# A change to a kernel

A Trainium2 kernel in raw Bass for eight cores. Each change is traced through the code before it is run; then its result is given, and at the end why.

## The inputs

From the reference program:

~~~python
D_MODEL = 1024
BATCH = 1
SEQ = 1024
DEPTH = 1
N_MEM = 256
MLSTM_HEADS = 4
MLSTM_HEAD_DIM = D_MODEL // 8
SB_HEADS = 4
SB_HEAD_DIM = D_MODEL // 16
MEM_HEADS = 4
MEM_HEAD_DIM = D_MODEL // 16
D_MLSTM = MLSTM_HEADS * MLSTM_HEAD_DIM
D_SB = SB_HEADS * SB_HEAD_DIM
D_MEMX = MEM_HEADS * MEM_HEAD_DIM
D_MIX = D_MLSTM + D_SB + D_MEMX
CONV_WIDTH = 4
CHUNK = 128
Q_BLOCK = 128
EPS = 1e-6
SPLIT_SIZES = (D_MLSTM,) * 5 + (MLSTM_HEADS, MLSTM_HEADS) + (D_SB,) * 4 + (D_MEMX,) * 2
D_IN = sum(SPLIT_SIZES)
kernel_name = "hybrid_mlstm_stickbreak_memxattn_layer"
_drawn_inputs = setup_inputs
def setup_inputs(seed: int = 0) -> dict:
    key = jax.random.key(seed)
    ks = jax.random.split(key, 16)
    f32 = jnp.float32
    nrm = lambda k, s: jax.random.normal(k, s, f32)
    return {
        "x": nrm(ks[0], (BATCH, SEQ, D_MODEL)),
        "mem": nrm(ks[1], (BATCH, N_MEM, D_MODEL)),
        "g_pre": 1.0 + 0.05 * nrm(ks[2], (D_MODEL,)),
        "w_in": nrm(ks[3], (D_MODEL, D_IN)) * D_MODEL ** -0.5,
        "conv_w": nrm(ks[4], (CONV_WIDTH, 2 * D_MLSTM)) * CONV_WIDTH ** -0.5,
        "conv_b": 0.01 * nrm(ks[5], (2 * D_MLSTM,)),
        "i_bias": 0.1 * nrm(ks[6], (MLSTM_HEADS,)),
        "f_bias": jnp.linspace(3.0, 6.0, MLSTM_HEADS, dtype=f32) + 0.1 * nrm(ks[7], (MLSTM_HEADS,)),
        "g_mlstm_head": 1.0 + 0.05 * nrm(ks[8], (D_MLSTM,)),
        "g_sb_head": 1.0 + 0.05 * nrm(ks[9], (D_SB,)),
        "g_mem_head": 1.0 + 0.05 * nrm(ks[10], (D_MEMX,)),
        "g_mem": 1.0 + 0.05 * nrm(ks[11], (D_MODEL,)),
        "w_mem_kv": nrm(ks[12], (D_MODEL, 2 * D_MEMX)) * D_MODEL ** -0.5,
        "w_out": nrm(ks[13], (D_MIX, D_MODEL)) * D_MIX ** -0.5,
        "g_post": 1.0 + 0.05 * nrm(ks[14], (D_MODEL,)),
    }
def setup_inputs(seed=0):
    import zlib
    import numpy as np
    out = dict(_drawn_inputs(seed))
    spreads = {}
    factors = {'conv_b': 21.575,
     'i_bias': 200.0,
     'g_mlstm_head': 15.199,
     'g_sb_head': 4.649,
     'g_mem_head': 4.639,
     'g_mem': 3.259}
    for name, (base, spread) in spreads.items():
        noise = np.random.default_rng([zlib.crc32(name.encode()), seed]).standard_normal(out[name].shape)
        drawn = base * np.exp(spread * noise) if base else spread * noise
        out[name] = __import__('jax').numpy.asarray(drawn.astype(out[name].dtype))
    for name, factor in factors.items():
        out[name] = (out[name] * factor).astype(out[name].dtype)
    return out
~~~

## The kernel

This version passes the check below. Parts that the changes do not touch are left out, as marked.

~~~python
from contextlib import ExitStack
import concourse.bass as bass
from concourse import mybir
ALU = mybir.AluOpType
ACT = mybir.ActivationFunctionType
AX_X = mybir.AxisListType.X
F32 = mybir.dt.float32
F32R = mybir.dt.float32r
BF16 = mybir.dt.bfloat16
NCORES = 8
P = 128
S = 1024
D = 1024
KT = D // P
NT = S // P
OWN = NT - 1
PRIOR = S - P
HALF = 512
NM = 256
H = 4
DH = 128
DA = 64
CW = 4
VW = DH + 1
HALO = 4
NQ = P + HALO
EPS = 1e-6
NEG = -1e30
# ... lines 29 to 35 stand in the diff
SLOT_OF = {"mem_k": 0, "mem_v": 1, "k_s": 2, "v_s": 3, "q_s": 0, "q_c": 1, "k_m0": 2, "q_m0": 3, "z_s": 0, "z_c": 1,
           "q_m1": 2, "k_m1": 3, "v_m0": 0, "v_m1": 1, "o_m0": 2, "o_m1": 3, "z_m0": 2, "z_m1": 3, "out3": 0}
PANELS = list(SLOT_OF)
PANEL_NO = {name: n for n, name in enumerate(PANELS)}
IN_SLOT = {name: [m for m in PANELS[:n + 1] if SLOT_OF[m] == SLOT_OF[name]] for n, name in enumerate(PANELS)}
PANEL_COL = {"k_s": C_KS, "q_s": C_QS, "v_s": C_VS, "q_c": C_QC, "k_m0": C_KM, "k_m1": C_KM + PW,
             "q_m0": C_QM, "q_m1": C_QM + PW, "z_s": C_ZS, "z_c": C_ZC, "v_m0": C_VM, "v_m1": C_VM + PW,
             "o_m0": C_OM, "o_m1": C_OM + PW, "z_m0": C_ZM, "z_m1": C_ZM + PW}
LAST_USE = {"mem_k": "mem_k1", "mem_v": "mem_v1", "k_s": "k_s11", "v_s": "v_s7", "q_s": "q_sc", "q_c": "q_sc",
# ... lines 45 to 47 left out
SPLIT_IN_PARTS = ("mem_k", "mem_v")
BANK = {"mem_k0": 4, "mem_k1": 5, "mem_v0": 2, "mem_v1": 3, "k_s00": 0, "k_s01": 1, "k_s10": 2, "k_s11": 3}
BANK |= {f"v_s{t}": t % 4 for t in range(NT)}
BANK |= {"q_sc": 2, "k_m00": 0, "k_m01": 1, "k_m10": 2, "k_m11": 3, "q_m0": 0, "q_m1": 1, "z_sc": 2, "q_m2": 3,
         "q_m3": 2, "k_m20": 0, "k_m21": 1, "k_m30": 2, "k_m31": 3, f"v_m{OWN}": 1,
         "o_m": 0}
BANK |= {f"v_m{t}": (2 + t) % 4 for t in range(OWN)}
BANK |= {"z_m": 1, "out0": 2, "out1": 3, "out2": 0}
GROUPS = list(BANK)
G = {name: n for n, name in enumerate(GROUPS)}
BANKS = 6
WARM_UP = 6
LOW = 2 * KT
WEIGHTS_STAY = [(0, i, k) for k in range(KT) for i in range(2)] + [(1, 0, k) for k in range(KT)]
# ... lines 62 to 69 stand in the diff
        at = {"next": -(-nc.sbuf_base // 64) * 64}
        size = {F32: 4, F32R: 4, BF16: 2}
        def region(nbytes):
            base = at["next"]
            at["next"] = base + -(-nbytes // 64) * 64
            assert at["next"] <= nc.sbuf_top, (at["next"], nc.sbuf_top)
            return {"at": base, "end": at["next"], "base": base}
        def place(reg, name, shape, dt=F32):
            n = size[dt]
            for d in shape[1:]:
                n *= d
            t = nc.alloc_sbuf_tensor_at(name, shape, dt, offset=reg["at"])
            reg["at"] += -(-n // 64) * 64
            assert reg["at"] <= reg["end"], name
            return t
        def again(reg, skip=0):
            return {"at": reg["base"] + skip, "end": reg["end"]}
        SLOT = KT * (PW + GW) * 4
        r_ht = region(2 * KT * S * 4)
        r_wh, r_wl = region(SLOTS * SLOT), region(SLOTS * SLOT)
        r_k = region(KT // 2 * S * 4)
        r_b = region(20 * 1024)
        r_v = region(NT * H * VW * 4)
        r_c = {"at": at["next"], "end": nc.sbuf_top}
        ht = place(r_ht, "ht", [P, 2, KT, S], F32R)
        x_raw = place(again(r_ht, KT * S * 4), "x_raw", [P, KT, S])
        whi = place(r_wh, "whi", [P, SLOTS, KT, PW + GW], F32R)
        wraw = place(again(r_wl), "wraw", [P, SLOTS, KT, PW + GW])
        wlo = place(again(r_wl), "wlo", [P, SLOTS, KT, PW + GW], F32R)
# ... lines 99 to 106 left out
        m_raw = place(again(r_b, KT * NM * 4), "m_raw", [P, KT, NM])
# ... lines 108 to 118 left out
        out_raw = [place(q, f"out_raw{i}", [P, KT, PW]) for i in range(2)]
        q2 = dict(q)
        g_row = place(q, "g_row", [P, D])
# ... lines 122 to 133 left out
        r_q["end"] = r_c["at"]
        o_sig = place(again(r_q), "o_sig", [P, H * P])
        r_kv = dict(r_c, base=r_c["at"])
        k_c = place(r_c, "k_c", [P, 2, NM])
        v_c = place(r_c, "v_c", [P, 2, H * DA])
        r_kv["end"] = r_c["at"]
        kw = place(again(r_kv), "kw", [P, 2, H, P])
        dm = place(r_c, "dm", [P, H, P])
        r_n = dict(r_c, base=r_c["at"])
        cst = place(r_c, "cst", [P, H, VW])
        ns = place(r_c, "ns", [P, H, VW])
        r_n["end"] = r_c["at"]
        q = again(r_n)
# ... lines 147 to 149 left out
        q_in = place(q, "q_in", [P, 2, NQ])
        r_os = dict(r_c, base=r_c["at"])
        os_ = place(r_c, "os", [P, 2 * H, DA])
        r_os["end"] = r_c["at"]
        q_twice = place(again(r_os), "q_twice", [P, H, 2, DA])
        r_gate = dict(r_c, base=r_c["at"])
# ... lines 156 to 170 stand in the diff
        r_sq = dict(r_c, base=r_c["at"])
        sq = place(r_c, "sq", [P, H * P])
        r_sq["end"] = r_c["at"]
        qs_lo = place(again(r_sq), "qs_lo", [P, H, P], F32R)
        ident = place(r_c, "ident", [P, P])
# ... lines 176 to 178 left out
        pt = place(r_c, "pt", [P, N_PT])
        la = place(r_c, "la", [P, NT, H])
        mm = place(r_c, "mm", [P, 2, H])
        cols = place(r_c, "cols", [P, NT + 2, H])
        lf_behind = cols[:, 0:OWN, :]
        epsc = place(r_c, "epsc", [P, 1])
        onec = place(r_c, "onec", [P, 1])
        ssx = place(r_c, "ssx", [P, NT + 2])
        rsx = place(r_c, "rsx", [P, NT + 2])
# ... lines 188 to 191 left out
        r8, ss8, u8, l8, cf8 = (place(r_c, name, [P, 2 * H]) for name in ("r8", "ss8", "u8", "l8", "cf8"))
        den, r4, ss4, u4, l4, cf4 = (place(r_c, n, [P, H]) for n in ("den", "r4", "ss4", "u4", "l4", "cf4"))
        sso = place(r_c, "sso", [P, 4])
        ms01 = place(r_c, "ms01", [P, 1])
        rso = place(r_c, "rso", [P, 1])
# ... lines 197 to 212 stand in the diff
            "mk_hi", "mk_lo", "mv_hi", "mv_lo", "hi_done", "lo_done"))
        kc_copied, ks_copied, kc_scaled, ks_scaled, ks_high, ks_lowed = (sem(n) for n in (
            "kc_copied", "ks_copied", "kc_scaled", "ks_scaled", "ks_high", "ks_lowed"))
        ks_moved = [sem(f"ks_moved{h}") for h in range(H)]
        qt_ready, qt_done, q_ready, q_low = sem("qt_ready"), sem("qt_done"), sem("q_ready"), sem("q_low")
        w_hi, w_lo, w_lo_dve = sem("w_hi"), sem("w_lo"), sem("w_lo_dve")
        gw_hi, gw_lo = sem("gw_hi"), sem("gw_lo")
        out_hi, out_lo = sem("out_hi"), sem("out_lo")
        pj_done = sem("pj_done")
        bank_free = [sem(f"bank_free{b}") for b in range(BANKS)]
        fabs_ready, fsoft, lf_ready, sums_done, gm_ready, gmt_done, mrow_ready = (sem(n) for n in (
            "fabs_ready", "fsoft", "lf_ready", "sums_done", "gm_ready", "gmt_done", "mrow_ready"))
        ct_done, cols_log, cols_ready, dm_masked, d_ready = (sem(n) for n in (
            "ct_done", "cols_log", "cols_ready", "dm_masked", "d_ready"))
        mem_scores_done, mx_ready, p_ready = sem("mem_scores_done"), sem("mx_ready"), sem("p_ready")
        p_turned, pct_ready, mem_sums_done, mem_sums_ready = (sem(n) for n in (
            "p_turned", "pct_ready", "mem_sums_done", "mem_sums_ready"))
        z_done, k_ready, b_ready, a_ready, t_done, t_copied, av_done, os_ready = (sem(n) for n in (
            "z_done", "k_ready", "b_ready", "a_ready", "t_done", "t_copied", "av_done", "os_ready"))
        cv_scaled, cv_first, cv_sum, cv_sig, cv_out = (sem(n) for n in (
            "cv_scaled", "cv_first", "cv_sum", "cv_sig", "cv_out"))
        zsc_sig, zsc_gate, g_sc, sc_ms, sc_rs, y_sc = (sem(n) for n in (
            "zsc_sig", "zsc_gate", "g_sc", "sc_ms", "sc_rs", "y_sc"))
        ones_set, v_ready, kt_done, kw_ready, kv_done = (sem(n) for n in (
            "ones_set", "v_ready", "kt_done", "kw_ready", "kv_done"))
        st_done, sd_ready, n_done, ns_first, cst_ready, inter_done = (sem(n) for n in (
            "st_done", "sd_ready", "n_done", "ns_first", "cst_ready", "inter_done"))
        m_ms, m_rs, o_ready, og_ready, z_sig, y_m = (sem(n) for n in (
            "m_ms", "m_rs", "o_ready", "og_ready", "z_sig", "y_m"))
        yt_done, yt_high, yt_low = sem("yt_done"), sem("yt_high"), sem("yt_low")
        out_squared, rso_ready, res_ready = sem("out_squared"), sem("rso_ready"), sem("res_ready")
        self_act, self_dve, self_pool = sem("self_act"), sem("self_dve"), sem("self_pool")
# ... lines 245 to 251 left out
        CONV = [("k", 0), ("k", 1)] + [("q", m) for m in range(H)] + [("k", 2), ("k", 3)]
        TAPS = [0, 2, 3, 4, 5, 1, 6, 7]
        def released(name):
            if name[:3] in ("k_m", "q_m"):
                return cv_scaled, CONV.index((name[0], int(name[3]))) + 1
            before = [n for n in GROUPS[:G[name] + 1] if BANK[n] == BANK[name] and n[:3] not in ("k_m", "q_m")]
            return bank_free[BANK[name]], len(before)
        def conv_tile(kind, a):
            if kind == "k":
                return k_m[:, H - 1, :] if a == 2 else conv_in[:, :], 0, k_m[:, a, :], H + a
            return q_in[:, a % 2, :], HALO, q_m[:, a, :], a
        def head_part(t, h):
            return t[DA * (h % 2):DA * (h % 2) + DA]
        def stacked(h):
            return k_stack[:, h, :] if h < H - 1 else k_stack3[:, :]
# ... lines 267 to 305 stand in the diff
            sp.dma_start(xr[:, :, :], x3[:, 0:4, :]).then_inc(s_x[0], 16)
            sp.dma_start(mraw[:, :, :], mem3).then_inc(s_mem, 16)
# ... lines 308 to 316 stand in the diff
                             ).then_inc(ks_moved[h], 16)
            for name in PANELS[4:PANEL_NO["q_m1"]]:
                panel(name)
            for h in range(H):
                low_keys(h)
# ... lines 322 to 338 stand in the diff
            sp.dma_start(gpost[:, :], bass.AP(g_post.tensor, 0, [[0, P], [1, D]])).then_inc(s_end, 16)
            for half in range(2):
                sp.wait_ge(res_ready, half + 1)
                cs = slice(HALF * half, HALF * half + HALF)
                sp.dma_start(out[:, cs], result[:, cs]).then_inc(s_result, 16)
            sp.wait_ge(s_result, 32)
        @block.gpsimd
        def _(pool):
            chain = Chain(pool, self_pool)
            chain(pool.memset(ident[:, :], 0.0))
            pool.affine_select(out=ident[:, :], in_=ident[:, :], compare_op=ALU.not_equal, fill=1.0, base=0,
                               pattern=[[-1, P]], channel_multiplier=1).then_inc(ident_ready, 1)
# ... lines 351 to 364 left out
            pool.affine_select(out=maskb[:, :], in_=maskb[:, :], compare_op=ALU.is_gt, fill=NEG, base=0,
                               pattern=[[-1, P]], channel_multiplier=1)
            pool.affine_select(out=maskd[:, :], in_=maskd[:, :], compare_op=ALU.is_ge, fill=NEG, base=0,
                               pattern=[[1, P]], channel_multiplier=-1).then_inc(consts_ready, 1)
            def low(name):
                n = PANEL_NO[name]
                pool.wait_ge(w_hi, n + 1 - len(SPLIT_IN_PARTS))
                w = wlo[:, SLOT_OF[name], :, 0:PW]
                pool.tensor_tensor(w, wraw[:, SLOT_OF[name], :, 0:PW], whi[:, SLOT_OF[name], :, 0:PW].bitcast(F32),
                                   ALU.subtract).then_inc(w_lo, 1)
# ... lines 375 to 381 stand in the diff
                    if name not in LOW_ON_DVE:
                        low(name)
            lows("k_s", "q_c")
            pool.wait_ge(factors_ready, 1)
            pool.wait_ge(bc_ready, 2)
            pool.wait_ge(kc_copied, 4)
            pool.tensor_tensor(k_c[:, :, :], k_c[:, :, :], rm_bc[:, :].unsqueeze(1).broadcast_to([P, 2, NM]), ALU.mult)
            pool.tensor_tensor(v_c[:, :, :], v_c[:, :, :], rsx[:, NT:NT + 2].unsqueeze(2).broadcast_to([P, 2, H * DA]),
                               ALU.mult).then_inc(kc_scaled, 1)
            lows("k_m0", "k_m0")
            pool.wait_ge(ks_copied, 4)
            pool.tensor_tensor(k_s[:, :, :], k_s[:, :, :], rs_bc[:, :].unsqueeze(1).broadcast_to([P, 2, S]), ALU.mult
# ... lines 394 to 400 stand in the diff
            lows("z_m0", "z_m1")
            for i in range(3):
                pool.wait_ge(out_hi, i + 1)
                cs = slice(PW * i, PW * i + PW)
                raw = out_raw[i][:, :, :] if i < 2 else x_raw[:, :, cs]
                pool.tensor_tensor(ht[:, 1, :, cs], raw, ht[:, 0, :, cs].bitcast(F32), ALU.subtract).then_inc(out_lo, 1)
            pool.wait_ge(w_hi, PANEL_NO["out3"] + 1 - len(SPLIT_IN_PARTS))
            slot = SLOT_OF["out3"]
            pool.tensor_tensor(wlo[:, slot, :, 0:PW], out_raw[0][:, :, :], whi[:, slot, :, 0:PW].bitcast(F32),
                               ALU.subtract).then_inc(w_lo, 1)
        @block.tensor
        def _(pe):
            htp, wp, mtp = (ht[:, 0], ht[:, 1]), (whi, wlo), (mt[:, 0], mt[:, 1])
            def wait_high(name):
                pe.wait_ge(w_hi, PANEL_NO[name] + 1 - len(SPLIT_IN_PARTS))
            def wait_low(name):
                if name in SPLIT_IN_PARTS:
                    return
                if name in LOW_ON_DVE:
                    pe.wait_ge(w_lo_dve, LOW_ON_DVE.index(name) + 1)
# ... lines 421 to 435 left out
            def features(name, panel, a, tok, first=0, end=3 * KT, src=htp):
# ... lines 437 to 440 left out
                b, slot = BANK[name], SLOT_OF[panel]
# ... lines 442 to 446 left out
            def tokens(name, panel, t, first=0, end=3 * KT):
                if first == 0:
                    open_group(name)
                n, src = (PW, mtp) if panel == "mem_v" else (PW + GW, htp)
                b, slot = BANK[name], SLOT_OF[panel]
                last = product(bank(b, n), lambda i, k: src[i][:, k, P * t:P * t + P],
                               lambda j, k: wp[j][:, slot, k, 0:n], WEIGHTS_MOVE, (panel,), first, end)
# ... lines 454 to 456 left out
            def tokens_pair(name, panel, t, first=0, end=3 * KT):
                if first == 0:
                    open_group(name)
                    wait_high(PANELS[PANEL_NO[panel] + 1])
                b, slot = BANK[name], SLOT_OF[panel]
                last = product(bank(b).rearrange("p (a n) -> p a n", a=2),
                               lambda i, k: htp[i][:, k, P * t:P * t + P],
                               lambda j, k: wp[j][:, slot:slot + 2, k, 0:PW], WEIGHTS_MOVE,
                               (panel, PANELS[PANEL_NO[panel] + 1]), first, end)
                if end == 3 * KT:
# ... lines 467 to 474 stand in the diff
                pe.wait_ge(mk_hi, k // 2 + 1)
# ... lines 476 to 483 stand in the diff
            for t in range(2):
                pe.wait_ge(mv_hi, 1)
                tokens(f"mem_v{t}", "mem_v", t, 0, KT)
                pe.wait_ge(mv_hi, 2)
                tokens(f"mem_v{t}", "mem_v", t, KT, LOW)
                pe.wait_ge(mv_lo, 1)
                tokens(f"mem_v{t}", "mem_v", t, LOW, LOW + KT // 2)
                pe.wait_ge(mv_lo, 2)
                tokens(f"mem_v{t}", "mem_v", t, LOW + KT // 2)
            for half in range(2):
                tok = slice(HALF * half, HALF * half + HALF)
                for k in range(KT):
                    pe.wait_ge(lo_done, KT * (half + 1) + k + 1)
                    for a in range(2):
                        features(f"k_s{half}{a}", "k_s", a, tok, 2 * k, 2 * k + 2)
                for a in range(2):
                    features(f"k_s{half}{a}", "k_s", a, tok, LOW)
            own = slice(PRIOR, S)
            wait_high("v_s")
            pe.wait_ge(gw_hi, 1)
            pe.wait_ge(gw_lo, 1)
            for t in range(NT):
# ... lines 506 to 525 left out
            pe.transpose(bank(7, P, P, H), la[:, OWN, :], ident[:, :]).then_inc(gmt_done, 1)
# ... lines 527 to 563 left out
            def sb_scores(h):
# ... lines 565 to 576 left out
                pe.matmul(bank(5, P, HALF - P), identb[:, :], maskb[:, :], start=False, stop=True).then_inc(z_done, 1)
            def sb_turn(h, part):
                pe.wait_ge(a_ready, h + 1)
                if h or part:
                    pe.wait_ge(t_copied, 2 * h + part)
# ... lines 582 to 591 left out
            def own_queries(m):
                b, panel, a = open_group(f"q_m{m}"), f"q_m{m // 2}", m % 2
                slot, tok = SLOT_OF[panel], slice(PRIOR - HALO, S)
# ... lines 595 to 708 left out
            for n in range(3):
                if n == 2:
                    pe.wait_ge(y_m, 1)
                    for m in range(H):
                        last = pe.transpose(bank(4, P, P * m), gates[:, P * m:P * m + P], ident[:, :])
# ... lines 714 to 724 left out
        def _(act):
            chain = Chain(act, self_act)
            def func(dst, src, f, **kwargs):
                return act.activation(dst, src, f, **kwargs)
            act.preload_act_table_set("natural_log_exp_and_others")
            def part_high(name, ks):
                slot = SLOT_OF[name]
                return func(whi[:, slot, ks, 0:PW], wraw[:, slot, ks, 0:PW], ACT.Copy)
            def high(name):
                act.wait_ge(s_raw[SLOT_OF[name]], 16 * sum(m != "mem_k" for m in IN_SLOT[name]))
                part_high(name, slice(0, KT)).then_inc(w_hi, 1)
# ... lines 736 to 742 stand in the diff
                tok = slice(HALF * half, HALF * half + HALF)
                for k in range(KT):
                    if k % 2 == 0:
                        act.wait_ge(s_xt[4 * half + k // 2], 16)
                    split_high(KT * (half + 1) + k, x_raw[:, k, tok], ht[:, 0, k, tok], PT_GPRE + k)
            def copy_group(name, dst, n, copied, count):
                act.wait_ge(pj_done, G[name] + 1)
                func(dst, bank(BANK[name], n), ACT.Copy).then_inc(copied, 1)
                act.wait_ge(copied, count)
                act.sem_inc(bank_free[BANK[name]], 1)
# ... lines 753 to 761 stand in the diff
                    act.wait_ge(s_mk[k // 2], 16)
                    part_high("mem_k", ks).then_inc(mk_hi, 1)
                    act.wait_ge(s_mt[k // 2], 16)
                split_high(k, m_raw[:, k, :], mt[:, 0, k, :], PT_GMEM + k)
            act.wait_ge(s_raw[SLOT_OF["mem_v"]], 16)
# ... lines 767 to 775 stand in the diff
                copy_group(f"mem_k{n}", k_c[:, n, :], NM, kc_copied, n + 1)
            for n in range(2):
                copy_group(f"mem_v{n}", v_c[:, n, :], NM, kc_copied, n + 3)
            x_high(1)
            high("v_s")
# ... lines 781 to 783 left out
            for a in range(2):
                copy_group(f"k_s0{a}", k_s[:, a, 0:HALF], HALF, ks_copied, a + 1)
            act.wait_ge(s_mem, 16)
            squares(NT, mraw[:, 0, :])
            for a in range(2):
                copy_group(f"k_s1{a}", k_s[:, a, HALF:S], HALF, ks_copied, a + 3)
# ... lines 790 to 792 left out
            act.wait_ge(consts_ready, 1)
            act.wait_ge(sq_dve, 5)
            chain(func(ssx[:, :], ssx[:, :], ACT.Ln, bias=epsc[:, :], scale=1.0 / D))
# ... lines 796 to 799 left out
            func(rs_bc[:, :], ps[:, 4 * HALF:6 * HALF], ACT.Copy).then_inc(bc_ready, 1)
            func(rm_bc[:, :], bank(6, NM), ACT.Copy).then_inc(bc_ready, 1)
            high("k_m0")
            def conv_first(n):
                src, first, dst, c = conv_tile(*CONV[n])
                act.wait_ge(cv_scaled, n + 1)
                func(dst, src[:, first:], ACT.Identity, bias=pt[:, PT_CB + c:PT_CB + c + 1],
                     scale=pt[:, PT_CW + 3 * KT + c:PT_CW + 3 * KT + c + 1]).then_inc(cv_first, 1)
            def conv_sigmoid(n):
                src, first, dst, c = conv_tile(*CONV[n])
                act.wait_ge(cv_sum, TAPS.index(n) + 1)
                func(src[:, first:], dst, ACT.Sigmoid).then_inc(cv_sig, 1)
            z = ps[:, 4 * HALF:6 * HALF]
            def sb_keep(h):
# ... lines 814 to 818 left out
                func(keep[:, :], z, ACT.Sigmoid, scale=-(DA ** -0.5)).then_inc(k_ready, 1)
            def sb_beta(h):
                if h:
                    act.wait_ge(t_done, 2 * h)
                func(beta[:, :], z, ACT.Sigmoid, scale=DA ** -0.5).then_inc(b_ready, 1)
            act.wait_ge(fabs_ready, 1)
            chain(func(fabs[:, :, :], fabs[:, :, :], ACT.Exp, scale=-1.0))
            func(fabs[:, :, :], fabs[:, :, :], ACT.Ln, bias=onec[:, :]).then_inc(fsoft, 1)
# ... lines 827 to 831 left out
            func(sq[:, 0:PW], bank(b, PW, PW), ACT.Copy, scale=rsx[:, OWN:OWN + 1]).then_inc(qt_ready, 1)
            act.wait_ge(qt_ready, 1)
            act.sem_inc(bank_free[BANK["q_sc"]], 1)
            act.wait_ge(cols_log, 1)
            func(cols[:, 0:NT + 1, :], cols[:, 0:NT + 1, :], ACT.Exp).then_inc(cols_ready, 1)
# ... lines 837 to 841 left out
            func(q_hi[:, :, :].rearrange("p m t -> p (m t)"), bank(5), ACT.Copy).then_inc(q_ready, 1)
            func(q_c[:, :, :].rearrange("p m t -> p (m t)"), bank(4, PW), ACT.Copy).then_inc(q_ready, 1)
            def high_keys(h):
                func(head_part(stacked(h), h), head_part(k_s, h)[:, h // 2, :], ACT.Copy).then_inc(ks_high, 1)
# ... lines 846 to 853 left out
            for h in range(H):
                at_max = 2 * (h % 2) + h // 2
                c = func(pc[:, NM * h:NM * h + NM], bank(4 + h % 2, NM, NM * (h // 2)), ACT.Exp,
                         bias=nmx[:, at_max:at_max + 1], scale=DA ** -0.5, accum_out=sums[:, h:h + 1])
# ... lines 858 to 862 left out
            for n in range(2):
                func(pc_t[:, HALF * n:HALF * n + HALF], bank(6 + n), ACT.Copy).then_inc(pct_ready, 1)
# ... lines 865 to 879 left out
            func(gates[:, HALF:D], bank(BANK["z_sc"]), ACT.Sigmoid, scale=own_rs).then_inc(zsc_sig, 1)
# ... lines 881 to 900 left out
            def copy_values(n, t):
# ... lines 902 to 906 left out
                act.sem_inc(bank_free[BANK[name]], 1)
# ... lines 908 to 913 left out
            act.sem_inc(bank_free[BANK["o_m"]], 1)
# ... lines 915 to 924 left out
            def high_out(i):
                act.wait_ge(s_out[i], 16)
                cs = slice(PW * i, PW * i + PW)
                func(ht[:, 0, :, cs], out_raw[i][:, :, :] if i < 2 else x_raw[:, :, cs], ACT.Copy).then_inc(out_hi, 1)
# ... lines 929 to 932 left out
            func(ytp_early[0][:, :, :].rearrange("p k t -> p (k t)"), bank(7), ACT.Copy).then_inc(yt_high, 1)
# ... lines 934 to 939 left out
            act.wait_ge(s_out[0], 32)
            func(whi[:, SLOT_OF["out3"], :, 0:PW], out_raw[0][:, :, :], ACT.Copy).then_inc(w_hi, 1)
# ... lines 942 to 948 left out
            func(ytp_late[0][:, :, :].rearrange("p k t -> p (k t)"), bank(4), ACT.Copy).then_inc(yt_high, 1)
            for n in range(3):
                act.wait_ge(pj_done, G[f"out{n}"] + 1)
                w, first = (HALF, 0) if n == 0 else (PW, HALF + PW * (n - 1))
# ... lines 953 to 955 left out
                if n == 1:
                    chain(func(ms01[:, :], sso[:, 0:1], ACT.Identity, bias=sso[:, 1:2]))
                    chain(func(ms01[:, :], ms01[:, :], ACT.Identity, bias=epsc[:, :], scale=1.0 / D))
            chain(func(sso[:, 3:4], sso[:, 2:3], ACT.Ln, bias=ms01[:, :], scale=1.0 / D))
            func(rso[:, :], sso[:, 3:4], ACT.Exp, scale=-0.5).then_inc(rso_ready, 1)
        @block.vector
        def _(dve):
            chain = Chain(dve, self_dve)
            def squares(t, src):
                chain(dve.scalar_tensor_tensor(out=ps[:, 6 * HALF:8 * HALF], in0=src, scalar=1.0, in1=src, op0=ALU.mult,
                                               op1=ALU.mult, accum_out=ssx[:, t:t + 1]))
                dve.sem_inc(sq_dve, 1)
            def split_low(n, raw, hi, lo, g):
                dve.wait_ge(hi_done, n + 1)
                dve.scalar_tensor_tensor(out=lo, in0=raw, scalar=pt[:, g:g + 1], in1=hi.bitcast(F32), op0=ALU.mult,
                                         op1=ALU.subtract).then_inc(lo_done, 1)
            def x_low(half):
                tok = slice(HALF * half, HALF * half + HALF)
                for k in range(KT):
                    split_low(KT * (half + 1) + k, x_raw[:, k, tok], ht[:, 0, k, tok], ht[:, 1, k, tok], PT_GPRE + k)
            def part_low(name, ks):
                slot = SLOT_OF[name]
                return dve.tensor_tensor(wlo[:, slot, ks, 0:PW], wraw[:, slot, ks, 0:PW],
                                         whi[:, slot, ks, 0:PW].bitcast(F32), ALU.subtract)
# ... lines 980 to 986 stand in the diff
                dve.wait_ge(mk_hi, n + 1)
                part_low("mem_k", slice(2 * n, 2 * n + 2)).then_inc(mk_lo, 1)
# ... lines 989 to 995 stand in the diff
            dve.wait_ge(s_x[0], 16)
            for t in (1, 3):
                squares(t, xr[:, t, :])
            dve.wait_ge(s_mem, 16)
            squares(NT + 1, mraw[:, 1, :])
# ... lines 1001 to 1003 left out
            dve.wait_ge(consts_ready, 1)
# ... lines 1005 to 1009 left out
            for part, rs in enumerate((rs_hi[:, :].bitcast(F32), rs_lo[:, :])):
                dve.tensor_tensor(diag[part][:, :, :], ident[:, :].unsqueeze(1).broadcast_to([P, NT + 2, P]),
                                  rs.unsqueeze(2).broadcast_to([P, NT + 2, P]), ALU.mult).then_inc(diag_ready, 1)
            for t in range(NT):
                dve.wait_ge(pj_done, G[f"v_s{t}"] + 1)
                b = BANK[f"v_s{t}"]
                dve.tensor_scalar(gt[:, t, :], bank(b, GW, PW), rsx[:, t:t + 1], None, ALU.mult)
# ... lines 1017 to 1032 stand in the diff
            chain(dve.tensor_tensor(lf[:, :, :], lf[:, :, :], per_head(ok), ALU.mult))
            for h in range(H):
                ins = dve.tensor_tensor_scan(lf_behind[:, ::-1, h], ones[:, 0:OWN], lf[:, OWN - 1::-1, h], 0.0,
                                             ALU.mult, ALU.add)
            ins.then_inc(lf_ready, 1)
            dve.wait_ge(sums_done, 1)
            prior = la[:, 0:OWN, :]
            chain(dve.tensor_tensor(prior, prior, bank(7, OWN * H, H).rearrange("p (t h) -> p t h", h=H), ALU.add))
            chain(dve.tensor_reduce(gm[:, :], prior.rearrange("p t h -> p h t"), AX_X, ALU.max))
            dve.tensor_tensor(gm[:, :], gm[:, :], bank(7, H), ALU.max)
            dve.tensor_copy(bcol[:, :], bank(7, H, NT * H))
            dve.tensor_tensor(la[:, OWN, :], la[:, OWN, :], bank(7, H, NT * H), ALU.subtract).then_inc(gm_ready, 1)
            dve.wait_ge(gmt_done, 1)
            chain(dve.tensor_reduce(mp[:, :], bank(7, P, 0, H), AX_X, ALU.max))
            chain(dve.tensor_tensor_scan(mrow[:, 0, :], ones[0:H, :], bank(7, P, P, H), NEG, ALU.mult, ALU.max))
            chain(dve.tensor_scalar(mrow[:, 0, :], mrow[:, 0, :], mp[:, :], None, ALU.max))
            dve.tensor_scalar(mdiag[:, :], ident[0:H, 0:H], mp[:, :], None, ALU.mult)
# ... lines 1050 to 1052 left out
            dve.tensor_tensor(cols[:, 0:OWN, :], prior, mm[:, 0, :].unsqueeze(1).broadcast_to([P, OWN, H]),
                              ALU.subtract)
            dve.tensor_tensor(cols[:, OWN, :], mm[:, 0, :], mm[:, 1, :], ALU.subtract)
            dve.scalar_tensor_tensor(out=cols[:, NT, :], in0=bcol[:, :], scalar=-1.0, in1=mm[:, 1, :], op0=ALU.mult,
                                     op1=ALU.subtract)
            dve.tensor_copy(cols[:, NT + 1, :], la[:, OWN, :]).then_inc(cols_log, 1)
            dve.tensor_tensor(dm[:, :, :], bank(7).rearrange("p (h t) -> p h t", h=H),
                              maskd[:, :].unsqueeze(1).broadcast_to([P, H, P]), ALU.add).then_inc(dm_masked, 1)
            def conv_scale(n):
                kind, a = CONV[n]
                src = conv_tile(kind, a)[0]
                dve.wait_ge(pj_done, G[f"k_m{a}1" if kind == "k" else f"q_m{a}"] + 1)
                if kind == "q":
# ... lines 1066 to 1068 left out
                    dve.tensor_tensor(src, src, rs_bc[:, PRIOR - HALO:S], ALU.mult).then_inc(cv_scaled, 1)
                else:
                    b = BANK[f"k_m{a}0"]
                    dve.tensor_tensor(src, ps[:, b * HALF:b * HALF + S], rs_bc[:, :], ALU.mult).then_inc(cv_scaled, 1)
            def conv_taps(n):
                kind, a = CONV[n]
                src, first, dst, c = conv_tile(kind, a)
# ... lines 1076 to 1086 left out
            def conv_gate(n):
                kind, a = CONV[n]
                src, first, dst, c = conv_tile(kind, a)
                dve.wait_ge(cv_sig, TAPS.index(n) + 1)
                dve.scalar_tensor_tensor(out=dst, in0=dst, scalar=DH ** -0.5 if kind == "k" else 1.0,
                                         in1=src[:, first:], op0=ALU.mult, op1=ALU.mult).then_inc(cv_out, 1)
# ... lines 1093 to 1096 left out
            def sb_share(h):
                dve.wait_ge(b_ready, h + 1)
                dve.tensor_tensor(beta[:, 0:S - 1], beta[:, 0:S - 1], keep[:, 1:S], ALU.mult).then_inc(a_ready, 1)
            def sb_turned(h, part):
                dve.wait_ge(t_done, 2 * h + part + 1)
                if h:
                    dve.wait_ge(av_done, h)
                dve.tensor_copy(share_t[:, HALF * part:HALF * part + HALF], bank(6)).then_inc(t_copied, 1)
# ... lines 1105 to 1118 left out
            dve.tensor_scalar(nmx[:, :], mx[:, :], -(DA ** -0.5), None, ALU.mult).then_inc(mx_ready, 1)
# ... lines 1120 to 1136 left out
            dve.sem_inc(zsc_gate, 1)
            dve.sem_inc(bank_free[BANK["z_sc"]], 1)
# ... lines 1139 to 1165 left out
            dve.tensor_copy(os_[:, 0:H, :].rearrange("p h e -> p (h e)"), bank(7, H * DA)).then_inc(os_ready, 1)
# ... lines 1167 to 1170 left out
            dve.memset(vm[:, :, :, DH:VW], 1.0).then_inc(ones_set, 1)
# ... lines 1172 to 1179 left out
            def weighted_keys(t):
# ... lines 1181 to 1183 left out
                dve.tensor_tensor(kw[:, t % 2, :, :], bank(4).rearrange("p (h e) -> p h e", h=H),
                                  cols[:, t, :].unsqueeze(2).broadcast_to([P, H, P]), ALU.mult).then_inc(kw_ready, 1)
# ... lines 1186 to 1209 left out
            dve.wait_ge(kv_done, OWN)
# ... lines 1211 to 1232 left out
            for h in range(H):
                ins = dve.scalar_tensor_tensor(out=gates[:, P * h:P * h + P], in0=ns[:, h, 0:DH],
# ... lines 1235 to 1241 left out
            dve.wait_ge(s_end, 32)
            for n in range(3):
                w, first = (HALF, 0) if n == 0 else (PW, HALF + PW * (n - 1))
                dve.wait_ge(out_squared, n + 1)
                chain(dve.tensor_tensor(result[:, first:first + w], bank(BANK[f"out{n}"], w), gpost[:, first:first + w],
                                        ALU.mult))
            dve.wait_ge(rso_ready, 1)
            for half in range(2):
# ... lines 1250 to 1283 stand in the diff
~~~

## The check

Each version is built for the chip and then run in the instruction-level simulator with its race detector on. The run must end, and the outputs must be finite and agree with the reference within bounds. A version can fail by a data race, a semaphore race, a deadlock, NaN or inf, wrong values, a read of memory that it has not written, or a refusal by the build. The simulator fills memory that was never written with NaN and refuses most reads of bytes that still belong to an earlier tile.

## Change 1, to the kernel above

~~~diff
--- before.py
+++ after.py
@@ -29,7 +29,6 @@
 C_QM, C_KM, C_VM, C_OM, C_ZM, C_IF = 0, 512, 1024, 1536, 2048, 2560
 C_QS, C_KS, C_VS, C_ZS, C_QC, C_ZC = 2568, 2824, 3080, 3336, 3592, 3848
 PT_CW, PT_CB, PT_GPRE, PT_GMEM, N_PT = 0, 32, 40, 48, 56
-N_ROWS = PT_GMEM
 PW = 256
 GW = 2 * H
 SLOTS = 4
@@ -62,8 +61,8 @@
 WEIGHTS_MOVE = [(i, 0, k) for k in range(KT) for i in range(2)] + [(0, 1, k) for k in range(KT)]
 OUT_EARLY = [(i, j, k) for k in range(H, KT) for i, j in ((0, 0), (1, 0), (0, 1))]
 OUT_LATE = [(i, j, k) for k in range(H) for i, j in ((0, 0), (1, 0), (0, 1))]
-def hybrid_block(nc, x, x_t, valid, mem, mem_t, g_pre, w_in, conv_w, conv_b, i_bias, f_bias, g_mlstm_head, g_sb_head,
-                 g_mem_head, g_mem, w_mem_kv, w_out, g_post, out):
+IN_PANELS = list(PANEL_COL)
+def hybrid_block(nc, x, x_t, gate_in, mem, mem_t, params, w_in, w_gate, w_mem, w_out, g_head, g_post, out):
     with ExitStack() as ctx:
         def sem(name):
             return ctx.enter_context(nc.semaphore(name))
@@ -156,15 +155,16 @@
         gates = place(r_c, "gates", [P, D])
         r_gate["end"] = r_c["at"]
         q = again(r_gate)
-        prow = place(q, "prow", [N_ROWS, P])
-        g_mem_rows = place(q, "g_mem_rows", [KT, P])
         q_c = place(again(r_gate), "q_c", [P, 2, P])
+        gw_raw = place(again(r_gate), "gw_raw", [P, KT, GW])
+        q["at"] += 2 * P * 4
         tri = place(q, "tri", [P, 2, P])
         mrow = place(q, "mrow", [H, 2, P])
         gt = place(q, "gt", [P, NT, 2 * H])
         lf, fabs = (place(q, name, [P, NT, H]) for name in ("lf", "fabs"))
-        gbias = place(q, "gbias", [P, 2 * H])
-        ok, okneg = (place(q, name, [P, NT]) for name in ("ok", "okneg"))
+        gate_par = place(q, "gate_par", [P, NT + 2 * H])
+        ok, gbias = gate_par[:, 0:NT], gate_par[:, NT:NT + 2 * H]
+        okneg = place(q, "okneg", [P, NT])
         gm, bcol = (place(q, name, [P, H]) for name in ("gm", "bcol"))
         mdiag = place(q, "mdiag", [H, H])
         rs_hi, rs_lo = place(q, "rs_hi", [P, NT + 2], F32R), place(q, "rs_lo", [P, NT + 2])
@@ -197,16 +197,15 @@
         ps = ctx.enter_context(nc.psum_tensor("ps", [P, 8 * HALF], F32))
         def bank(b, n=HALF, off=0, parts=P):
             return ps[0:parts, b * HALF + off:b * HALF + off + n]
-        s_par, s_gmem, s_gate, s_gw, s_grow, s_end, s_result = (sem(n) for n in (
-            "s_par", "s_gmem", "s_gate", "s_gw", "s_grow", "s_end", "s_result"))
+        s_par, s_gate, s_gw, s_grow, s_end, s_result = (sem(n) for n in (
+            "s_par", "s_gate", "s_gw", "s_grow", "s_end", "s_result"))
         s_mt, s_mk = ([sem(f"{name}{i}") for i in range(KT // 2)] for name in ("s_mt", "s_mk"))
         s_xt = [sem(f"s_xt{i}") for i in range(8)]
         s_mem = sem("s_mem")
         s_x = [sem(f"s_x{i}") for i in range(3)]
         s_raw = [sem(f"s_raw{i}") for i in range(SLOTS)]
         s_out = [sem(f"s_out{i}") for i in range(3)]
-        ident_ready, consts_ready, pt_done, pt_ready = (sem(n) for n in (
-            "ident_ready", "consts_ready", "pt_done", "pt_ready"))
+        ident_ready, consts_ready = sem("ident_ready"), sem("consts_ready")
         sq_act, sq_dve, factors_ready, diag_ready, bc_done, bc_ready = (sem(n) for n in (
             "sq_act", "sq_dve", "factors_ready", "diag_ready", "bc_done", "bc_ready"))
         mk_hi, mk_lo, mv_hi, mv_lo, hi_done, lo_done = (sem(n) for n in (
@@ -267,39 +266,27 @@
         block = ctx.enter_context(nc.Block())
         @block.sync
         def _(sp):
-            w_in3 = w_in.rearrange("(k p) n -> p k n", p=P)
-            w_mem3 = w_mem_kv.rearrange("(k p) n -> p k n", p=P)
-            w_out3 = w_out.rearrange("(k p) n -> p k n", p=P)
             x3 = x.rearrange("(t p) d -> p t d", p=P)
-            xt3 = x_t.rearrange("(k p) t -> p k t", p=P)
             mem3 = mem.rearrange("(t p) d -> p t d", p=P)
             def panel(name):
                 n, slot = PANEL_NO[name], SLOT_OF[name]
                 if n >= SLOTS:
                     sp.wait_ge(pj_done, G[LAST_USE[IN_SLOT[name][-2]]] + 1)
-                if name in ("mem_k", "mem_v"):
-                    src = w_mem3[:, :, PW * n:PW * n + PW]
-                else:
-                    src = w_in3[:, :, PANEL_COL[name]:PANEL_COL[name] + PW]
+                src = w_mem[n] if name in ("mem_k", "mem_v") else w_in[IN_PANELS.index(name)]
                 sp.dma_start(wraw[:, slot, :, 0:PW], src).then_inc(s_raw[slot], 16)
                 if name == "v_s":
-                    sp.dma_start(wraw[:, slot, :, PW:PW + GW], w_in3[:, :, C_IF:C_IF + GW]).then_inc(s_gw, 16)
-            sp.dma_start(g_mem_rows[:, :], g_mem.rearrange("(c p) -> c p", p=P)).then_inc(s_gmem, 16)
+                    sp.dma_start(gw_raw[:, :, :], w_gate).then_inc(s_gw, 16)
+            sp.dma_start(pt[:, :], params).then_inc(s_par, 16)
             for n in range(KT // 2):
                 ks = slice(2 * n, 2 * n + 2)
-                sp.dma_start(wraw[:, SLOT_OF["mem_k"], ks, 0:PW], w_mem3[:, ks, 0:PW]).then_inc(s_mk[n], 16)
-                sp.dma_start(m_raw[:, ks, :], mem_t.rearrange("(k p) t -> p k t", p=P)[:, ks, :]).then_inc(s_mt[n], 16)
-            row = 0
-            for src, n in ((conv_w.rearrange("j (c p) -> (j c) p", p=P), CW * KT),
-                           (conv_b.rearrange("(c p) -> c p", p=P), KT), (g_pre.rearrange("(c p) -> c p", p=P), KT)):
-                sp.dma_start(prow[row:row + n, :], src).then_inc(s_par, 16)
-                row += n
+                sp.dma_start(wraw[:, SLOT_OF["mem_k"], ks, 0:PW], w_mem[0][:, ks, :]).then_inc(s_mk[n], 16)
+                sp.dma_start(m_raw[:, ks, :], mem_t[:, ks, :]).then_inc(s_mt[n], 16)
             panel("mem_v")
             panel("k_s")
             def tokens_in(half):
                 for part in range(4):
                     ks, tok = slice(2 * part, 2 * part + 2), slice(HALF * half, HALF * half + HALF)
-                    sp.dma_start(x_raw[:, ks, tok], xt3[:, ks, tok]).then_inc(s_xt[4 * half + part], 16)
+                    sp.dma_start(x_raw[:, ks, tok], x_t[half][:, ks, :]).then_inc(s_xt[4 * half + part], 16)
             tokens_in(0)
             tokens_in(1)
             panel("v_s")
@@ -308,9 +295,7 @@
             sp.dma_start(xr_more[0][:, :, :], x3[:, 4:6, :]).then_inc(s_x[1], 16)
             sp.wait_ge(pj_done, G["mem_v1"] + 1)
             sp.dma_start(xr_more[1][:, :, :], x3[:, 6:8, :]).then_inc(s_x[2], 16)
-            for i, src in enumerate((i_bias, f_bias)):
-                sp.dma_start(gbias[:, H * i:H * i + H], bass.AP(src.tensor, 0, [[0, P], [1, H]])).then_inc(s_gate, 16)
-            sp.dma_start(ok[:, :], valid).then_inc(s_gate, 16)
+            sp.dma_start(gate_par[:, :], gate_in).then_inc(s_gate, 16)
             def low_keys(h):
                 sp.wait_ge(ks_lowed, h + 1)
                 sp.dma_start(head_part(stacked(h), h + 1).bitcast(F32), head_part(ks_low, h)[:, h // 2, :].bitcast(F32)
@@ -322,17 +307,15 @@
             for name in PANELS[PANEL_NO["q_m1"]:PANEL_NO["z_m0"]]:
                 panel(name)
             sp.wait_ge(av_done, H)
-            for i, src in enumerate((g_mlstm_head, g_sb_head, g_mem_head)):
-                n, first = (H * DH, 0) if i == 0 else (H * DA, H * DH + (i - 1) * H * DA)
-                sp.dma_start(g_row[:, first:first + n], bass.AP(src.tensor, 0, [[0, P], [1, n]])).then_inc(s_grow, 16)
+            sp.dma_start(g_row[:, :], bass.AP(g_head.tensor, 0, [[0, P], [1, D]])).then_inc(s_grow, 16)
             for i in range(2):
-                sp.dma_start(out_raw[i][:, :, :], w_out3[:, :, PW * i:PW * i + PW]).then_inc(s_out[i], 16)
+                sp.dma_start(out_raw[i][:, :, :], w_out[i]).then_inc(s_out[i], 16)
             panel("z_m0")
             panel("z_m1")
             sp.wait_ge(out_lo, 1)
-            sp.dma_start(out_raw[0][:, :, :], w_out3[:, :, 3 * PW:4 * PW]).then_inc(s_out[0], 16)
+            sp.dma_start(out_raw[0][:, :, :], w_out[3]).then_inc(s_out[0], 16)
             sp.wait_ge(pj_done, G["v_m5"] + 1)
-            sp.dma_start(x_raw[:, :, 2 * PW:3 * PW], w_out3[:, :, 2 * PW:3 * PW]).then_inc(s_out[2], 16)
+            sp.dma_start(x_raw[:, :, 2 * PW:3 * PW], w_out[2]).then_inc(s_out[2], 16)
             sp.wait_ge(kt_done, OWN)
             sp.wait_ge(st_done, 1)
             sp.dma_start(x_own[:, :], x[PRIOR:S, :]).then_inc(s_end, 16)
@@ -375,7 +358,7 @@
                 if name == "v_s":
                     pool.wait_ge(gw_hi, 1)
                     g = slice(PW, PW + GW)
-                    pool.tensor_tensor(wlo[:, SLOT_OF[name], :, g], wraw[:, SLOT_OF[name], :, g],
+                    pool.tensor_tensor(wlo[:, SLOT_OF[name], :, g], gw_raw[:, :, :],
                                        whi[:, SLOT_OF[name], :, g].bitcast(F32), ALU.subtract).then_inc(gw_lo, 1)
             def lows(first, end):
                 for name in PANELS[PANEL_NO[first]:PANEL_NO[end] + 1]:
@@ -394,7 +377,7 @@
                                ).then_inc(ks_scaled, 1)
             lows("q_m0", "o_m0")
             pool.wait_ge(zsc_gate, 1)
-            pool.wait_ge(s_grow, 48)
+            pool.wait_ge(s_grow, 16)
             pool.tensor_tensor(gates[:, HALF:D], gates[:, HALF:D], g_row[:, HALF:D], ALU.mult).then_inc(g_sc, 1)
             pool.wait_ge(o_ready, 1)
             pool.tensor_tensor(o_sig[:, :], o_sig[:, :], g_row[:, 0:HALF], ALU.mult).then_inc(og_ready, 1)
@@ -467,8 +450,6 @@
                     last.then_inc(pj_done, 1)
                 return last
             pe.wait_ge(ident_ready, 1)
-            pe.wait_ge(s_gmem, 16)
-            pe.transpose(bank(7, KT), g_mem_rows[:, :], ident[0:KT, 0:KT]).then_inc(pt_done, 1)
             for _ in range(WARM_UP):
                 pe.matmul(bank(0, P), ident[:, :], ident[:, :], start=True, stop=True)
             for k in range(KT):
@@ -476,8 +457,6 @@
                 pe.wait_ge(lo_done, k + 1)
                 for n in range(2):
                     features(f"mem_k{n}", "mem_k", n, slice(0, NM), 2 * k, 2 * k + 2, src=mtp)
-            pe.wait_ge(s_par, 16 * 3)
-            pe.transpose(bank(6, N_ROWS), prow[:, :], ident[0:N_ROWS, 0:N_ROWS]).then_inc(pt_done, 1)
             pe.wait_ge(mk_lo, KT // 2)
             for n in range(2):
                 features(f"mem_k{n}", "mem_k", n, slice(0, NM), LOW, src=mtp)
@@ -736,7 +715,7 @@
                 if name == "v_s":
                     act.wait_ge(s_gw, 16)
                     g = slice(PW, PW + GW)
-                    func(whi[:, SLOT_OF[name], :, g], wraw[:, SLOT_OF[name], :, g], ACT.Copy).then_inc(gw_hi, 1)
+                    func(whi[:, SLOT_OF[name], :, g], gw_raw[:, :, :], ACT.Copy).then_inc(gw_hi, 1)
             def split_high(n, raw, dst, g):
                 func(dst, raw, ACT.Copy, scale=pt[:, g:g + 1]).then_inc(hi_done, 1)
             def x_high(half):
@@ -753,9 +732,7 @@
             def squares(t, src):
                 chain(func(ps[:, 4 * HALF:6 * HALF], src, ACT.Square, accum_out=ssx[:, t:t + 1]))
                 act.sem_inc(sq_act, 1)
-            act.wait_ge(pt_done, 1)
-            chain(func(pt[:, PT_GMEM:N_PT], bank(7, KT), ACT.Copy))
-            act.sem_inc(pt_ready, 1)
+            act.wait_ge(s_par, 16)
             for k in range(KT):
                 if k % 2 == 0:
                     ks = slice(k, k + 2)
@@ -767,9 +744,6 @@
             for half in range(2):
                 ks = slice(KT // 2 * half, KT // 2 * half + KT // 2)
                 part_high("mem_v", ks).then_inc(mv_hi, 1)
-            act.wait_ge(pt_done, 2)
-            chain(func(pt[:, 0:N_ROWS], bank(6, N_ROWS), ACT.Copy))
-            act.sem_inc(pt_ready, 1)
             high("k_s")
             x_high(0)
             for n in range(2):
@@ -980,7 +954,7 @@
             def low(name):
                 dve.wait_ge(w_hi, PANEL_NO[name] + 1 - len(SPLIT_IN_PARTS))
                 part_low(name, slice(0, KT)).then_inc(w_lo_dve, 1)
-            dve.wait_ge(pt_ready, 1)
+            dve.wait_ge(s_par, 16)
             for n in range(KT // 2):
                 for k in (2 * n, 2 * n + 1):
                     split_low(k, m_raw[:, k, :], mt[:, 0, k, :], mt[:, 1, k, :], PT_GMEM + k)
@@ -989,7 +963,6 @@
             for half in range(2):
                 dve.wait_ge(mv_hi, half + 1)
                 part_low("mem_v", slice(KT // 2 * half, KT // 2 * half + KT // 2)).then_inc(mv_lo, 1)
-            dve.wait_ge(pt_ready, 2)
             dve.tensor_copy(sel[:, :, :], ident[0:H, 0:H].unsqueeze(2).broadcast_to([H, H, P]))
             x_low(0)
             x_low(1)
@@ -1017,16 +990,16 @@
                 chain(dve.tensor_scalar(v_s[:, t, :], bank(b, PW), rsx[:, t:t + 1], None, ALU.mult))
                 dve.sem_inc(bank_free[b], 1)
             def per_head(t):
-                return t[:, :].unsqueeze(2).broadcast_to([P, NT, H])
-            dve.wait_ge(s_gate, 48)
-            chain(dve.tensor_tensor(gt[:, :, :], gt[:, :, :], gbias[:, :].unsqueeze(1).broadcast_to([P, NT, 2 * H]),
+                return t.unsqueeze(2).broadcast_to([P, NT, H])
+            dve.wait_ge(s_gate, 16)
+            chain(dve.tensor_tensor(gt[:, :, :], gt[:, :, :], gbias.unsqueeze(1).broadcast_to([P, NT, 2 * H]),
                                     ALU.add))
             i_pre, f_pre = gt[:, :, 0:H], gt[:, :, H:2 * H]
             dve.scalar_tensor_tensor(out=fabs[:, :, :], in0=f_pre, scalar=-1.0, in1=f_pre, op0=ALU.mult, op1=ALU.max
                                      ).then_inc(fabs_ready, 1)
-            chain(dve.tensor_scalar(okneg[:, :], ok[:, :], -1.0, -NEG, ALU.add, ALU.mult))
+            chain(dve.tensor_scalar(okneg[:, :], ok, -1.0, -NEG, ALU.add, ALU.mult))
             chain(dve.tensor_tensor(la[:, :, :], i_pre, per_head(ok), ALU.mult))
-            chain(dve.tensor_tensor(la[:, :, :], la[:, :, :], per_head(okneg), ALU.add))
+            chain(dve.tensor_tensor(la[:, :, :], la[:, :, :], per_head(okneg[:, :]), ALU.add))
             dve.wait_ge(fsoft, 1)
             chain(dve.scalar_tensor_tensor(out=lf[:, :, :], in0=f_pre, scalar=0.0, in1=fabs[:, :, :], op0=ALU.min,
                                            op1=ALU.subtract))
@@ -1250,34 +1223,45 @@
                 cs = slice(HALF * half, HALF * half + HALF)
                 dve.scalar_tensor_tensor(out=result[:, cs], in0=result[:, cs], scalar=rso[:, :], in1=x_own[:, cs],
                                          op0=ALU.mult, op1=ALU.add).then_inc(res_ready, 1)
-_SHARED = ["g_pre", "w_in", "conv_w", "conv_b", "i_bias", "f_bias", "g_mlstm_head", "g_sb_head",
-           "g_mem_head", "g_mem", "w_mem_kv", "w_out", "g_post"]
 def kernel(**inputs):
     import numpy as np
     import concourse.bacc as bacc
     from concourse.bass_utils import run_bass_kernel_spmd
     nc = bacc.Bacc("TRN2", target_bir_lowering=False, num_devices=1)
     f32 = mybir.dt.float32
-    shared = {f"in_{name}": np.ascontiguousarray(inputs[name]) for name in _SHARED}
-    args = [nc.dram_tensor("in_x", (S, D), f32, kind="ExternalInput").ap(),
-            nc.dram_tensor("in_x_t", (D, S), f32, kind="ExternalInput").ap(),
-            nc.dram_tensor("in_valid", (P, NT), f32, kind="ExternalInput").ap(),
-            nc.dram_tensor("in_mem", (NM, D), f32, kind="ExternalInput").ap(),
-            nc.dram_tensor("in_mem_t", (D, NM), f32, kind="ExternalInput").ap()]
-    args += [nc.dram_tensor(n, a.shape, mybir.dt.from_np(a.dtype), kind="ExternalInput").ap()
-             for n, a in shared.items()]
-    args.append(nc.dram_tensor("out", (P, D), f32, kind="ExternalOutput").ap())
-    hybrid_block(nc, *args)
-    x = np.ascontiguousarray(inputs["x"])[0]
-    mem = np.ascontiguousarray(inputs["mem"])[0]
-    mem_t = np.ascontiguousarray(mem.T)
+    whole = np.ascontiguousarray
+    def panels(w, cols, n):
+        return whole(np.stack([w.reshape(KT, P, w.shape[1])[:, :, c:c + n].transpose(1, 0, 2) for c in cols]))
+    def columns(a):
+        return a.reshape(-1, P).T
+    x = whole(inputs["x"])[0]
+    mem = whole(inputs["mem"])[0]
+    w_in = inputs["w_in"]
+    shared = {
+        "in_mem": mem,
+        "in_mem_t": whole(mem.T.reshape(KT, P, NM).transpose(1, 0, 2)),
+        "in_params": whole(np.concatenate([columns(inputs[n]) for n in ("conv_w", "conv_b", "g_pre", "g_mem")], axis=1)),
+        "in_w_in": panels(w_in, [PANEL_COL[n] for n in IN_PANELS], PW),
+        "in_w_gate": panels(w_in, [C_IF], GW)[0],
+        "in_w_mem_kv": panels(inputs["w_mem_kv"], [0, PW], PW),
+        "in_w_out": panels(inputs["w_out"], range(0, D, PW), PW),
+        "in_g_head": np.concatenate([inputs[n] for n in ("g_mlstm_head", "g_sb_head", "g_mem_head")]),
+        "in_g_post": whole(inputs["g_post"]),
+    }
+    bias = np.concatenate([inputs["i_bias"], inputs["f_bias"]])
     maps = []
     for c in range(NCORES):
         own_x = np.zeros((S, D), x.dtype)
         own_x[S - P * (c + 1):] = x[:P * (c + 1)]
-        ok = np.zeros((P, NT), np.float32)
-        ok[:, OWN - c:] = 1.0
-        maps.append({"in_x": own_x, "in_x_t": np.ascontiguousarray(own_x.T), "in_valid": ok, "in_mem": mem,
-                     "in_mem_t": mem_t, **shared})
+        gate_in = np.zeros((P, NT + 2 * H), np.float32)
+        gate_in[:, OWN - c:NT] = 1.0
+        gate_in[:, NT:] = bias
+        turned = own_x.T.reshape(KT, P, 2, HALF).transpose(2, 1, 0, 3)
+        maps.append({"in_x": own_x, "in_x_t": whole(turned), "in_gate": gate_in, **shared})
+    names = ["in_x", "in_x_t", "in_gate", "in_mem", "in_mem_t", "in_params", "in_w_in", "in_w_gate", "in_w_mem_kv",
+             "in_w_out", "in_g_head", "in_g_post"]
+    args = [nc.dram_tensor(n, maps[0][n].shape, f32, kind="ExternalInput").ap() for n in names]
+    args.append(nc.dram_tensor("out", (P, D), f32, kind="ExternalOutput").ap())
+    hybrid_block(nc, *args)
     r = run_bass_kernel_spmd(nc, maps, core_ids=list(range(NCORES)))
     return np.concatenate([r.results[c]["out"] for c in range(NCORES)], axis=0)[None]
~~~

### Trace

**Step 1. Hunks in order.**
- `N_ROWS` goes; `IN_PANELS = list(PANEL_COL)` arrives with a new signature.
- In `r_gate`, `prow` and `g_mem_rows` go. `gw_raw` is placed at the base, `q["at"]` skips 1024 bytes, and `gate_par` holds `ok` and `gbias`.
- Semaphores `s_gmem`, `pt_done` and `pt_ready` go.
- SP: one DMA fills `pt`. Panels, `x_t`, `mem_t` and `w_out` arrive pre-arranged, gate weights go to `gw_raw`, and there is one `gate_par` DMA and one `g_row` DMA.
- Pool: the gate low part reads `gw_raw`; the `s_grow` wait becomes 16.
- PE: two transposes into banks 7 and 6 go, with their waits.
- ACT: two copies into `pt` go; it waits `s_par` 16; the gate high part reads `gw_raw`.
- DVE: `pt_ready` 1 becomes `s_par` 16; `pt_ready` 2, in front of the `sel` copy, goes; `s_gate` becomes 16.
- Host: arrays are packed.

**Step 2. Layout of `r_gate`.** The old `prow` took 128*4 = 512 bytes and `g_mem_rows` 512, so `tri` began at 1024. The new `q["at"] += 2 * P * 4` is also 1024. `q_c` takes bytes 0 to 1023 and `gw_raw` takes 8*8*4 = 256 bytes at 0. `gate_par` is 16*4 = 64 bytes, where `gbias` and `ok` took 64 each. The region is no fuller than before.

**Step 3. Is `gw_raw` safe against `q_c`?** SP writes it with `s_gw` 16. ACT waits `act.wait_ge(s_gw, 16)`, copies, and increments `gw_hi`. Pool waits `gw_hi` 1, reads, and increments `gw_lo`. PE waits `pe.wait_ge(gw_lo, 1)` before the first `v_s` group. The `q_c` copy reads bank 4 much later, after query work on PE that follows those groups. The PE order carries Pool's read to it, though the exact wait in front of `q_c` is in left-out lines. Both operands of Pool's subtract are SBUF with shape [128, 8, 8]. Nothing printed is open here.

**Step 4. `pt` contents.** `columns(conv_w)` reshapes (4, 1024) to (32, 128) and turns it into 32 columns, with column j*8 + c. Then `conv_b` fills 32 to 39, `g_pre` 40 to 47 and `g_mem` 48 to 55. That is 56 = `N_PT`, and the bases match `PT_CB`, `PT_GPRE` and `PT_GMEM`. One DMA gives `s_par` 16, and both ACT and DVE wait for 16.

**Step 5. Weight and token packing.** For `k_s`, `IN_PANELS.index` is 0 and the host column is `PANEL_COL["k_s"]`. For a middle panel such as `z_s` both sides use the same list, and for `z_m1` the index is the last. `w_mem[n]` has n = 1 for `mem_v`, column 256. `w_mem[0][:, ks, :]` is [128, 2, 256], like its target. `turned` has shape (2, 128, 8, 512) with element [half, p, k, t] = x[512*half + t, 128*k + p]. `x_t[half][:, ks, :]` is [128, 2, 512], the target's shape. `w_out[3]`, `w_out[2]` and `w_out[i]` are columns 768, 512 and 256*i. These agree.

**Step 6. Gate and head parameters.** `gate_in[:, OWN - c:NT] = 1.0` fills 1 column on core 0 and 8 on core 7. The bias fills columns 8 to 15, i first. `g_head` joins 512 + 256 + 256 = 1024 in the order the three DMAs used. The counts of 16 match one DMA each. `per_head` now takes an AP: `ok` already is one, and `okneg[:, :]` is passed as one.

**Step 7. Removed PE work.** Banks 7 and 6 lose a writer and a reader together. The `WARM_UP` matmuls read `ident`, and `pe.wait_ge(ident_ready, 1)` stays in front of them. Whether any left-out line names a removed semaphore is not visible.

**Step 8. What else did `pt_ready` order?** The removed block had a second effect. DVE executes
`dve.tensor_copy(sel[:, :, :], ident[0:H, 0:H]...)`.
`ident` is written on Pool by `pool.memset(ident...)` and then by `pool.affine_select(out=ident...)`, which increments `ident_ready`. The old chain was: Pool increments `ident_ready`, PE waits for it, PE transposes and increments `pt_done`, ACT waits `pt_done`, ACT increments `pt_ready`, and DVE waits `pt_ready` 2. Does some other path remain?

DVE's waits before the copy, in order:
- `s_par` 16, from an SP DMA that SP issues with no wait.
- `hi_done` 1, 2 for the first trip, up to 7, 8 for the last: ACT increments.
- `mk_hi` 1 to 4: ACT increments.
- `mv_hi` 1 and 2: ACT increments.

ACT, before those increments, waits only `s_par` 16, `s_mk[0..3]`, `s_mt[0..3]` and `s_raw[SLOT_OF["mem_v"]]` 16. All are DMA semaphores. SP issues these DMAs before any wait: the `mem_k` parts, the `m_raw` parts, and `panel("mem_v")` with n = 1 below `SLOTS`, so no `pj_done` wait. Pool and PE appear nowhere in the chain.

**Step 9. Is a hidden wait possible there?** The original lines 980 to 995 are fully covered by the two diff hunks and the two printed `mk_hi` lines. ACT's stretch from `squares` to `mv_hi` is likewise covered by hunks and printed lines. `Chain(dve, self_dve)` concerns DVE's own increments. The later `dve.wait_ge(consts_ready, 1)` comes after the copy. The Trainium skill's overview says engines run in parallel and synchronise only through semaphores. So Pool's write of `ident[0:4, 0:4]` and DVE's read of it are ordered by nothing.

**Step 10. Would another failure be met first?** In time, Pool probably finishes `ident` well before DVE has done 8 splits and 6 weight parts, so NaN or stale values in `sel` are unlikely in the run. The fault is in ordering. `sel` is built from these bytes, and the read is a true overlap in SBUF between two engines.

**Step 11. ACT and other readers of `ident`.** The `diag` products on DVE follow `consts_ready`, which Pool raises after both `ident` writes in its program, so those have a semaphore. Only the `sel` copy lost its cover. No new wait can fail to be met, so no deadlock shows.

**Step 12. Weighing.** The packing, counts and layout close. The one fault found is the unordered Pool write and DVE read of `ident`, present on every schedule as a missing edge and expected to be reported by the race detector. The remaining doubt is whether the detector judges by ordering edges or only by actual overlap. The forecast is a data race on `ident`.

Verdict before the run: it fails with a data race (chance of passing: 10 in 100).

### Result

The version failed with a data race.

~~~text
RaceCondition: Single-core race (core 0)
READ(ident_121) without proper synchronization with prior op WRITE(ident_121) which is Pool instruction #7, but this READ is only synchronized with Pool instructions through #4.
Prior Instruction I-238 :  PL TensorScalarAffineSelect out=[dt.float32@ident_121_set:[[128, 128], [1, 128]]] in=[R[Pool_val_1065353216_239], dt.float32@ident_121_set:[[128, 128], [1, 128]]] base=0 pattern=[[-1, 128]] channel_multiplier=1 compare_op=AluOpType.not_equal fill_value=nan  update:S[ident_ready]++1
Current Instruction I-2154 : DVE TensorCopy out=[dt.float32@sel_98_set:[[512, 4], [1, 512]]] in=[dt.float32@ident_121_set:[[128, 4], [1, 4], [0, 128]]] 
~~~

## Trying a fix

Step 8 already found this fault. The READ of `ident_121` is the DVE TensorCopy I-2154 into `sel_98`; the WRITE is Pool's `affine_select` I-238, Pool instruction #7, which raises `ident_ready`. DVE is synchronized with Pool only through #4. A repair must order the `sel` copy after `ident_ready` 1.

~~~diff
--- before.py
+++ after.py
@@ -964,4 +964,5 @@
                 dve.wait_ge(mv_hi, half + 1)
                 part_low("mem_v", slice(KT // 2 * half, KT // 2 * half + KT // 2)).then_inc(mv_lo, 1)
+            dve.wait_ge(ident_ready, 1)
             dve.tensor_copy(sel[:, :, :], ident[0:H, 0:H].unsqueeze(2).broadcast_to([H, H, P]))
             x_low(0)
~~~

The new wait names the increment attached to the `affine_select` that writes `ident`, so the read follows both Pool writes. The count is 1 as on PE, and Pool's printed lines up to that increment contain no wait on DVE, so no deadlock is expected. The remaining risk is a second edge lost with the removed PE transposes, for example on reused `r_gate` bytes or in a left-out line; the printed lines show none. Chance of passing: 82 in 100.

The patched version passed the check.

The run confirms that `dve.wait_ge(ident_ready, 1)` supplies the missing edge and that no other fault stops this version in the check; the patched version was not run on a chip. It cures the fault. DVE waits for the last write of `ident` and no longer through PE and ACT, so the direct load of `pt` and the rest of the change stay. The printed code shows no second place to mend.

## Why change 1 failed

The deciding rule is in the overview of the Trainium skill: engines have separate instruction streams and synchronize only through semaphores. Before the change, `dve.wait_ge(pt_ready, 2)` protected the `sel` copy, through ACT's and PE's waits.

The edge is missing on a chip too, and an early read would put wrong selector values in `sel`. Pool likely finishes first; whether a chip run would be harmed is unclear (not run).

The trace in hindsight. The forecast before the first run was right. Step 8 decided it by asking what else `pt_ready` ordered, and step 9 confirmed that no left-out line lies in those stretches of DVE and ACT.

The result settles step 12's doubt: the detector reports the missing ordering. Step 3 rested on left-out lines for the wait before the `q_c` copy, step 7 left open whether hidden lines name a removed semaphore, and step 10's timing was a guess (not run). The patched version passed the check with only the wait added, so neither the `gw_raw` reuse nor a removed name makes it fail there.

To carry over. When a change deletes a step together with its semaphores or waits, list every later read and write behind the deleted waits, and check that each is still ordered after the earlier accesses it conflicts with, including for buffers the deleted step merely read, such as `ident`.
